# Encoder layers with latent attention, memory attention, gated convolution and Winograd-form projections

A Trainium2 kernel in Tile, and a series of changes to it. Each change is traced through the code, then its result is given.

The kernel runs encoder layers over 512 tokens of width 2048; each large projection in `group` is seven block products `P1` to `P7`, and `mm3` forms each product from high and low F32R halves. `Program` holds a list of steps with weight units: loads go out on `nc.sync` into eight `raw` tiles, accumulating loads go out on `nc.gpsimd`, and preparation turns a tile into `wh` and `wl` tiles ahead of the step that uses them. Larger results stay in 19 `slab` tiles, matmul results in `bank` tiles, and short rows in four `piece` tiles. Much work for the other engines is put in the first-in, first-out `pr.queue` with `pr.defer` and is forced by `pr.until` where an operand is needed. PE, SP and Pool keep the order of the code, and waits between engines follow from the tiles that are written and read.

## The inputs

The reference program's inputs, by name, type and shape:

~~~text
x: float32 [1, 512, 2048]
mem: float32 [1, 256, 2048]
positions: int32 [1, 512]
pre_norm_g: float32 [2, 2048]
w_in: float32 [2, 2048, 4928]
q_norm_g: float32 [2, 512]
w_uq: float32 [2, 512, 1536]
kv_norm_g: float32 [2, 256]
w_ukv: float32 [2, 256, 2048]
conv_w: float32 [2, 3, 512]
mem_norm_g: float32 [2, 2048]
w_mk: float32 [2, 2048, 512]
w_mv: float32 [2, 2048, 512]
w_o: float32 [2, 2048, 2048]
post_norm_g: float32 [2, 2048]
~~~

## The kernel

This version passes the check below. Parts that the changes do not touch are left out, as marked.

~~~python
import concourse.bass as bass
import concourse.tile as tile
from concourse import mybir
from concourse.masks import make_identity
F32 = mybir.dt.float32
F32R = mybir.dt.float32r
I32 = mybir.dt.int32
AF = mybir.ActivationFunctionType
ALU = mybir.AluOpType
AX = mybir.AxisListType
P = 128
D = 2048
S = 512
KT = D // P
NT = S // P
MT = 256
HEADS = 8
NOPE = 128
ROPE = 64
HALF = ROPE // 2
QR_ = 512
KVR = 256
EPS = 1e-6
O_Q, O_KV, O_PE = 0, 512, 768
O_GB, O_GC, O_XI, O_QM, O_G = 832, 1344, 1856, 2368, 2880
SC_MLA = 192 ** -0.5
SC_MEM = 128 ** -0.5
INV_FREQ = [
# ... lines 29 to 34 left out
def inv_two_pi_parts(n, bits=12):
    from fractions import Fraction
    pi = Fraction(3141592653589793238462643383279502884197169399375105820974944592307816406286209, 10 ** 78)
    rest = 1 / (2 * pi)
    parts = []
    for _ in range(n):
        e = 0
# ... lines 42 to 44 left out
        part = Fraction(m) / Fraction(2) ** e
        parts.append(float(part))
        rest -= part
    return parts
MAGIC = 1.5 * 2.0 ** 23
TWO_PI = 6.283185307179586
PI_DOWN = 3.1415925
RAW, PIECES, SLABS = 8, 4, 19
class Unit:
    def __init__(self, key, loads=None, more=None, sums=(), then=(), place=None, alloc=None, gain=None, parts=1):
        self.key = key
        self.loads = loads or {}
        self.more = more
        self.sums, self.then = sums, then
        self.place = place
        self.alloc = alloc
        self.gain = gain
        self.parts = parts
class Program:
    def __init__(self, nc, raw, hi, lo, ahead=2, loads_ahead=6, more_ahead=5):
        self.nc = nc
        self.pools = raw, hi, lo
        self.ahead, self.loads_ahead, self.more_ahead = ahead, loads_ahead, more_ahead
        self.steps = []
        self.early = 0
        self.queue = []
    def begin_loads(self, n):
        def f():
            self.early = n
            self.load(n)
        return f
    def begin_prep(self, n):
        return lambda: self.prep(n)
    def add(self, fn, units=(), room=0.0, ahead=None):
        self.steps.append((list(units), fn, room, self.ahead if ahead is None else ahead))
    def defer(self, cost, fn):
        self.queue.append((cost, fn))
    def until(self, there):
        while not there():
            self.queue.pop(0)[1]()
    def settle(self):
        while self.queue:
            self.queue.pop(0)[1]()
    def run(self):
# ... lines 89 to 107 left out
        def load(upto):
            upto = max(upto, self.early)
            while at["load"] < min(upto, len(seq)):
                u = seq[at["load"]]
                for key, srcs in u.loads.items():
                    t = u.place() if u.place else raw.tile([P, 1024], F32, tag="raw", name=f"wr{len(tiles)}")
                    off = 0
                    for src in srcs:
                        off = move(nc.sync, t, off, src)
                    tiles[key] = t[:, :off]
                at["load"] += 1
        def more(c):
            u = seq[c]
            move(nc.gpsimd, tiles[u.key], 0, u.more, accum_op=ALU.add)
        self.load = load
        def prep(upto):
            while at["prep"] < min(upto, len(seq)):
# ... lines 125 to 135 left out
                if u.alloc is None:
                    hi = hip.tile([P, 1024], F32R, tag="wh", name=f"wh{c}")
                    lo = lop.tile([P, 1024], F32R, tag="wl", name=f"wl{c}")
# ... lines 139 to 172 left out
def encoder(tc, x, xt, mem, memt, positions, columns, w_in, q_norm_g, w_uq, kv_norm_g, w_ukv,
# ... lines 174 to 178 left out
    def pool(name, bufs=1, **kw):
        return es.enter_context(tc.tile_pool(name=name, bufs=bufs, **kw))
# ... lines 181 to 191 left out
    G = {}
    n_id = [0]
    def nm(s):
        n_id[0] += 1
        return f"{s}_{n_id[0]}"
    def bank(name="ps", dt=F32):
        return banks.tile([P, 512], dt, tag="bank", name=nm(name))
    def slab(name, dt=F32):
        return slabs.tile([P, D], dt, tag="slab", name=nm(name))
    def scrap(name, w=512, dt=F32):
        return piece.tile([P, 512], dt, tag="piece", name=nm(name))[:, :w]
    def small(w=1, tag="st"):
        return stat.tile([P, w], F32, tag=tag, name=nm(tag))
    def mm3(ps, a, b, first, last, **kw):
        (ah, al), (bh, bl) = a, b
        nc.tensor.matmul(ps, ah, bh, start=first, stop=False, **kw)
        nc.tensor.matmul(ps, ah, bl, start=False, stop=False, **kw)
        nc.tensor.matmul(ps, al, bh, start=False, stop=last, **kw)
    def split_to(hi, lo, src):
        nc.scalar.copy(hi, src)
        nc.vector.tensor_tensor(lo, src, hi.bitcast(F32), op=ALU.subtract)
    def rsqrt_mean(ssq, n, w=1, more=EPS, on=None):
        ms = small(w, "ms")
        (on or nc.gpsimd).tensor_scalar(ms, ssq, 1.0 / n, more, op0=ALU.mult, op1=ALU.add)
# ... lines 216 to 218 left out
    def row(t, src):
        nc.sync.dma_start(t, src.partition_broadcast(P))
    def setup():
# ... lines 222 to 226 left out
        identr = const.tile([P, P], F32R, name="identr")
        nc.vector.tensor_copy(identr, ident)
        nc.scalar.copy(small(1, "ms"), G["onesr"][:, :1].bitcast(F32))
        mhalf = const.tile([P, 4], F32, name="mhalf")
        nc.gpsimd.memset(mhalf, -0.5)
        G.update(ident=identr.bitcast(F32), identr=identr, mhalf=mhalf, junk=const.tile([P, 512], mybir.dt.bfloat16, name="junk"))
        n = KT * depth
        cols = const.tile([P, 2 * n + 12 * depth], F32, name="cols")
# ... lines 235 to 239 left out
    def positions_load():
        pi = G["posi"] = const.tile([P, NT], I32, name="posi")
        with nc.allow_non_contiguous_dma("positions"):
            nc.sync.dma_start(pi, positions.rearrange("o (t p) -> p (o t)", p=P))
        G["inv"] = const.tile([P, HALF], F32, name="inv")
        row(G["inv"], inv_freq)
    def tables():
        n = NT * HALF
        v = {}
        def begin():
            v["scr"] = slab("ropescr").rearrange("p (i n) -> p i n", n=n)
            pf = const.tile([P, NT], F32, name="posf")
# ... lines 252 to 268 left out
        def wave(shift):
            def g():
                q, f, tot, c = (v["scr"][:, i, :] for i in (2, 3, 4, 5))
                name = "cos2" if shift else "sin2"
                dst = G[name] = const.tile([P, NT, 2, HALF], F32, name=name)
# ... lines 274 to 297 left out
    LEFT = {"P1": "A11", "P2": "A12", "P3": "S4", "P4": "A22", "P5": "S1", "P6": "S2", "P7": "S3"}
    class Left:
        def __init__(self, by_tokens):
            self.by_tokens = by_tokens
            self.ops = {}
        def split(self, name, p, src):
            t = self.ops[name, p] = slab(f"{name}{p}", F32R)
            c = src.shape[-1]
            split_to(t[:, :1024].rearrange("p (k c) -> p k c", c=c), t[:, 1024:].rearrange("p (k c) -> p k c", c=c), src)
        def there(self, name, kt, tt):
            return (name, tt if self.by_tokens else kt // 4) in self.ops
# ... lines 309 to 315 left out
        def put_off(fn, *args, **kw):
            pr.defer(1.2, lambda: fn(*args, **kw))
        def split(name, src):
            pr.defer(1.2, lambda: left.split(name, p, src))
# ... lines 320 to 327 left out
    def combine_turned(left, x):
        u = slab("sums").rearrange("p (a k c) -> p a k c", a=2, k=4)
        two = range(2)
        def views(p):
            return [x[h][g][:, 4 * p:4 * p + 4, :] for h in two for g in two]
        def split(name, p, src):
            pr.defer(1.2, lambda: left.split(name, p, src))
        def negated(name, p, src):
            t = left.ops[name, p] = slab(f"{name}{p}", F32R)
            hi, lo = (t[:, o:o + 1024].rearrange("p (k c) -> p k c", k=4) for o in (0, 1024))
            nc.scalar.activation(hi, src, AF.Copy, scale=-1.0)
            nc.vector.scalar_tensor_tensor(lo, src, -1.0, hi.bitcast(F32), op0=ALU.mult, op1=ALU.subtract)
        def sum_of(o, a, b, op):
            pr.defer(1.2, lambda: nc.vector.tensor_tensor(o, a, b, op=op))
        for p in two:
            a11, a12, a21, a22 = views(p)
            sum_of(u[:, p], a22, a21, ALU.subtract)
        for p in two:
            split("S1", p, u[:, p])
        for p in two:
            sum_of(u[:, p], u[:, p], views(p)[0], ALU.add)
        for p in two:
            pr.defer(1.2, lambda p=p: negated("S2", p, u[:, p]))
        for p in two:
            sum_of(views(p)[1], views(p)[1], u[:, p], ALU.subtract)
        for p in two:
            split("S4", p, views(p)[1])
        for p in two:
            sum_of(views(p)[2], views(p)[0], views(p)[2], ALU.subtract)
        for p in two:
            split("S3", p, views(p)[2])
        for p in two:
            split("A22", p, views(p)[3])
    HEAD = [["P1"], ["P2"], ["P5"], ["P6", "P3"], ["P7"], ["P4"]]
    FIRST = [["P1"], ["P2"], ["P5"], ["P6"], ["P3"], ["P7"], ["P4"]]
    STEADY = [["P1"], ["P5", "P2"], ["P6", "P3"], ["P7"], ["P4"]]
    SECOND = [["P2"], ["P1"], ["P5"], ["P6", "P3"], ["P7"], ["P4"]]
    LATE = [["P2"], ["P1"], ["P5", "P6", "P3"], ["P7"], ["P4"]]
    def group(left, key, w, block, slot, passes, final, hold=None, by_two=False, direct=None):
        bk = {}
        apart, late = passes is HEAD or passes is FIRST, passes is LATE
        onto = {"P4": "P6"} if apart else {"P6": "P1", "P7": "P1", "P4": "P1"}
        shared = late or passes is SECOND
        kept = []
        def place():
            if len(kept) % 2 == 0:
                kept.append(slab("B12"))
                return kept[-1][:, :1024]
            kept.append(None)
            return kept[-2][:, 1024:]
        def unit(q, c):
            def of(name, loads=(), more=None, sums=(), then=(), **kw):
                at = {"B11": (0, 0), "B12": (0, 1), "B21": (1, 0), "B22": (1, 1)}
                k = lambda n: (key, n, c)
                return Unit(k(name), {k(to): [block(*at[n], c)] for to, n in loads}, more and block(*at[more], c),
                            [(k(a), k(b)) for a, b in sums], [(k(a), k(b)) for a, b in then], **kw)
            if q == "P1":
                return of("P1" if apart else "T", [("P1" if apart else "T", "B11")])
            if q == "P2":
                return of("P2", [("P2", "B21")])
            if q == "P4":
                return of("T", more="B21", alloc=hold)
            if late:
                return {"P5": lambda: of("T", [("B12", "B12")], sums=[("T", "B12")], place=place),
                        "P6": lambda: of("T", [("B22", "B22")], sums=[("T", "B22")]),
                        "P3": lambda: of("B22", then=[("B12", "B22")]),
                        "P7": lambda: of("B12")}[q]()
            if passes is STEADY and q == "P5":
                return of("T", [("B12", "B12")], sums=[("T", "B12")])
            return {"P5": lambda: of("T", [("T", "B11")] if apart else [], more="B12"), "P6": lambda: of("T", more="B22"),
                    "P3": lambda: of("B22", [("B22", "B22")]), "P7": lambda: of("B22", more="B12")}[q]()
        plus = lambda o, a, b: nc.vector.tensor_tensor(o, a, b, op=ALU.add)
        def ended(q, tt):
            ps = bk[q][tt][:, :w]
            s = {(i, j): slot(i, j, tt) for i in range(2) for j in range(2)}
            if q == "P1":
                if apart:
                    nc.scalar.copy(s[1, 0], ps)
                elif passes is STEADY:
                    nc.scalar.copy(s[0, 0], ps)
                else:
# ... lines 409 to 445 left out
        def banks_for(q):
            if q in onto:
                bk[q] = bk[onto[q]]
            else:
                bk[q] = [bank(q), bank(q)]
        def products(q, c, tt, ops):
            hi, lo = (a.rearrange("p (j c) -> p j c", j=2) for a in ops)
            pr.until(lambda: left.there(LEFT[q], 2 * c, tt))
            chained = q in onto
            for j in range(2):
                mm3(bk[q][tt][:, :w], left.stationary(LEFT[q], 2 * c + j, tt), (hi[:, j, :], lo[:, j, :]),
                    c == 0 and j == 0 and not chained, c == 3 and j == 1, **({"skip_group_check": True} if chained else {}))
        def step(q, c):
            def f(*ops):
                if c == 0:
                    banks_for(q)
                for tt in range(2):
                    products(q, c, tt, ops[0])
                    if c == 3:
                        ended(q, tt)
            return f
        def two(q, c):
            def f(*ops):
                banks_for(q)
                for tt in range(2):
                    for d in range(2):
                        products(q, c + d, tt, ops[d])
            return f
        def whole(q):
            def f(*ops):
                banks_for(q)
                for tt in range(2):
                    for c in range(4):
                        products(q, c, tt, ops[c])
                    ended(q, tt)
# ... lines 481 to 500 left out
    def turned_load(h, g):
        X = G["X"][h][g] = slab("X").rearrange("p (k c) -> p k c", c=256)
        nc.sync.dma_start(X.rearrange("p k c -> p (k c)"), xt[h, g])
    def row_load(key, src, t):
        def f():
            G[key, t] = slab("rows")
            nc.sync.dma_start(G[key, t], src[t * P:(t + 1) * P, :])
        return f
    def row_squares(key, t, ssq):
        def f():
            rows = G.pop((key, t))
            if t % 2 == 0:
                G[key, "ssq"] = small(NT, "ssq4")
            nc.scalar.activation(rows, rows, AF.Square, accum_out=G[key, "ssq"][:, t % 2:t % 2 + 1])
            if t % 2:
                ms = G.pop((key, "ssq"))[:, :2]
                nc.vector.tensor_scalar(ms, ms, 1.0 / D, EPS, op0=ALU.mult, op1=ALU.add)
                nc.gpsimd.tensor_tensor(ssq, ms, G["mhalf"][:, :2], op=ALU.pow)
        return f
    def factor_row(name, ps, r):
        row = G[name] = scrap("row", 256)
        wide = scrap("wide", 256).rearrange("p (t c) -> p t c", c=P)
        nc.vector.tensor_copy(wide, r.rearrange("p (t o) -> p t o", o=1).broadcast_to([P, 2, P]))
        for t in range(2):
            nc.tensor.transpose(ps[:, t * P:(t + 1) * P], wide[:, t], G["ident"])
        nc.vector.tensor_copy(row, ps[:, :256])
    def turned_gain(h, g, a):
        X = G["X"][h][g]
        for k in range(4 * a, 4 * a + 4):
            nc.scalar.activation(X[:, k, :], X[:, k, :], AF.Copy, scale=G["g1_0"][:, 8 * g + k:8 * g + k + 1])
    def turned_both(h, g, ks):
        X = G["X"][h][g]
        for k in ks:
            nc.vector.scalar_tensor_tensor(X[:, k, :], X[:, k, :], G["g1_0"][:, 8 * g + k:8 * g + k + 1], G[f"rx{h}"],
                                           op0=ALU.mult, op1=ALU.mult)
    def turned_scale(h, g, p):
        X = G["X"][h][g][:, 4 * p:4 * p + 4, :]
        r = G[f"rx{h}"].rearrange("p (o c) -> p o c", o=1).broadcast_to([P, 4, 256])
        nc.vector.tensor_tensor(X, X, r, op=ALU.mult)
    def transpose_rows(l, t, src, quarters=range(4), on=None):
        if quarters[0] == 0:
            G[f"hT{t}"] = slab("hT").rearrange("p (k c) -> p k c", c=P)
        hT = G[f"hT{t}"]
        g = G[f"g1_{l}"].rearrange("p (k o) -> p k o", o=1)
        for q in quarters:
            ps = bank("hps")
            for j in range(4):
                nc.tensor.transpose(ps[:, j * P:(j + 1) * P], src[:, (4 * q + j) * P:(4 * q + j + 1) * P], G["ident"])
            if (on or (nc.vector if t < 2 else nc.scalar)) is nc.vector:
                nc.vector.tensor_tensor(hT[:, 4 * q:4 * q + 4, :], ps.rearrange("p (j c) -> p j c", j=4),
                                        g[:, 4 * q:4 * q + 4, :].broadcast_to([P, 4, P]), op=ALU.mult)
            else:
                for j in range(4):
                    nc.scalar.activation(hT[:, 4 * q + j, :], ps[:, j * P:(j + 1) * P], AF.Copy,
                                         scale=g[:, 4 * q + j, :])
    def left_half(tt, halves=(0, 1)):
        hT = G[f"hT{tt}"]
        for h in halves:
            G["left"].split(("A11", "A12")[h], tt, hT[:, 8 * h:8 * h + 8, :])
# ... lines 560 to 564 left out
    def projection(l):
        def block(cols, w):
            def f(h, j, c):
                r = h * 1024 + c * 256
                return w_in[l, r:r + 256, cols[j]:cols[j] + w].rearrange("(a p) c -> p a c", p=P)
            return f
        C = {}
        def own(*names):
            def f():
                for n in names:
                    C[n] = slab(n).rearrange("p (t c) -> p t c", t=NT)
            return f
        def slot_of(a, b):
            return lambda i, j, tt: C[(a, b)[j]][:, 2 * i + tt, :]
# ... lines 579 to 592 left out
        def own_lat():
            two = [slab("lat") for _ in range(2)]
            C["lat"] = [two[t // 2][:, (t % 2) * 1024:(t % 2) * 1024 + 832] for t in range(NT)]
        lat = lambda i, j, tt: C["lat"][2 * i + tt][:, j * 416:(j + 1) * 416]
        skip = lambda i, j, tt: None
        L = G["left"]
# ... lines 599 to 606 left out
        return C, gs, owns
    def mem_kt(kt, sl=slice(None)):
        return tuple(t.rearrange("p (k c) -> p k c", c=256)[:, kt % 8, sl] for t in G["mT"][kt // 8])
    def mem_steps(l):
        def unit(name, w, kp):
            return Unit((name, l, kp), {(name, l, kp): [w[kp * 256:(kp + 1) * 256, :].rearrange("(a p) c -> p a c", p=P)]},
                        parts=2 if (name, l, kp) == ("mk", 0, 0) else 1)
        def turned(kp):
            def place():
                if kp % 4 == 0:
                    G.setdefault("mT", []).append((slab("mH", F32R), slab("mL", F32R)))
                return tuple(t[:, (kp % 4) * 512:(kp % 4 + 1) * 512] for t in G["mT"][kp // 4])
            return Unit(("mT", l, kp), {("mT", l, kp): [memt[:, 2 * kp:2 * kp + 2, :]]}, alloc=place,
                        gain=lambda: [G[f"gm_{l}"][:, 2 * kp + a:2 * kp + a + 1] for a in range(2)])
        def keys(kp):
            def f(*ops):
                wk = ops[-1]
                if kp == 0:
                    G["mk"] = [bank("mk") for _ in range(4)]
                    G["mv"] = [bank("mv") for _ in range(2)]
                kh, kl = (a.rearrange("p (j c) -> p j c", j=2) for a in wk)
                for j in range(2):
                    for i in range(4):
                        mm3(G["mk"][i][:, :MT], (kh[:, j, i * P:(i + 1) * P], kl[:, j, i * P:(i + 1) * P]),
                            mem_kt(2 * kp + j), kp == 0 and j == 0, kp == 7 and j == 1)
            return f
        def values(kp):
            def f(wv):
                vh, vl = (a.rearrange("p (j c) -> p j c", j=2) for a in wv)
                for t in range(2):
                    for j in range(2):
                        mm3(G["mv"][t], mem_kt(2 * kp + j, slice(t * P, (t + 1) * P)), (vh[:, j, :], vl[:, j, :]),
                            kp == 0 and j == 0, kp == 7 and j == 1)
                if kp == 7:
                    G.pop("mT")
            return f
        return [s for kp in range(8) for s in ((keys(kp), [turned(kp)] * (l == 0) + [unit("mk", w_mk[l], kp)], 0.8),
                                               (values(kp), [unit("mv", w_mv[l], kp)], 0.8))]
    def kept_away(n, l):
        d = G[n + "d"] = dram.tile([P, D], F32, name=f"{n}d{l}")
        nc.gpsimd.dma_start(d, G.pop(n).rearrange("p a b c -> p (a b c)").bitcast(F32))
    def values_out(l):
        vm = G["Vm"] = slab("Vm", F32R).rearrange("p (s t c) -> p s t c", s=2, t=2)
        for t in range(2):
            r = G["rm"][:, t:t + 1]
            nc.scalar.activation(vm[:, 0, t, :], G["mv"][t], AF.Copy, scale=r)
            nc.vector.scalar_tensor_tensor(vm[:, 1, t, :], G["mv"][t], r, vm[:, 0, t, :].bitcast(F32),
                                           op0=ALU.mult, op1=ALU.subtract)
        kept_away("Vm", l)
    def keys_out(l):
        km = G["Km"] = slab("Km", F32R).rearrange("p (s i c) -> p s i c", s=2, i=4)
        for i in range(4):
            ks = scrap("ks", MT)
            nc.vector.tensor_tensor(ks, G["mk"][i][:, :MT], G["rm_row"], op=ALU.mult)
            split_to(km[:, 0, i, :], km[:, 1, i, :], ks)
        kept_away("Km", l)
    def mem_turned_steps(l):
        st = {}
        def unit(q):
            def place():
                if q % 2 == 0:
                    st[q // 2] = slab("mHL", F32R)
                return tuple(st[q // 2][:, o:o + 512] for o in ((q % 2) * 512, 1024 + (q % 2) * 512))
            return Unit(("mT", l, q), {("mT", l, q): [memt[:, 2 * q:2 * q + 2, :]]}, alloc=place,
                        gain=lambda: [G[f"gm_{l}"][:, 2 * q + a:2 * q + a + 1] for a in range(2)])
        def step(q):
            def f(ops):
                if q % 2:
                    c = (q % 4 - 1) * 512
                    for i in range(2):
                        nc.gpsimd.dma_start(G["mTd"][2 * (q // 4) + i, :, c:c + 1024],
                                            st[q // 2][:, i * 1024:(i + 1) * 1024].bitcast(F32))
            return f
        return [(step(q), [unit(q)]) for q in range(8)]
    def mem_reload(h):
        two = slab("mH", F32R), slab("mL", F32R)
        for i in range(2):
            nc.gpsimd.dma_start(two[i], G["mTd"][2 * h + i])
        G.setdefault("mT", []).append(two)
    def mem_fetch():
        for n, k in (("Km", 4), ("Vm", 2)):
            t = slab(n, F32R)
            nc.gpsimd.dma_start(t, G[n + "d"])
            G[n] = t.rearrange("p (s i c) -> p s i c", s=2, i=k)
    def turn4(view, j, dst=None):
        ps = bank("tps")
        for t in range(NT):
            nc.tensor.transpose(ps[:, t * P:(t + 1) * P], view(t)[:, j * P:(j + 1) * P], G["ident"])
        return ps
    def y_slab(k):
        if k not in G["ys"]:
            G["ys"][k] = slab("y").rearrange("p (j c) -> p j c", j=4)
        return G["ys"][k]
    def gate_turn(j, view, c):
        def f():
            ps = turn4(view, c)
            nc.scalar.activation(y_slab(j // 4)[:, j % 4, :], ps, AF.Silu)
        return f
    def conv_turn(l, c, C):
        def f():
            u = turn4(lambda t: C["gc"][:, t, :], c)
            y, w = y_slab(2)[:, c, :], G[f"cw{l}"]
            nc.vector.tensor_scalar_mul(y, u, w[:, 1, c:c + 1])
            nc.vector.scalar_tensor_tensor(y[:, 1:], u[:, :S - 1], w[:, 0, c:c + 1], y[:, 1:], op0=ALU.mult, op1=ALU.add)
            nc.vector.scalar_tensor_tensor(y[:, :S - 1], u[:, 1:], w[:, 2, c:c + 1], y[:, :S - 1],
                                           op0=ALU.mult, op1=ALU.add)
            g = turn4(lambda t: C["gb"][:, t, :], c)
            nc.vector.tensor_tensor(y, y, g, op=ALU.mult)
        return f
    def qm_turn(j, C):
        def f():
            if j == 0:
                G["Qm"] = tuple(slab(n, F32R).rearrange("p (i c) -> p i c", i=4) for n in ("QmH", "QmL"))
            ps = turn4(lambda t: C["qm"][:, t, :], j)
            hi, lo = G["Qm"][0][:, j, :], G["Qm"][1][:, j, :]
            nc.scalar.activation(hi, ps, AF.Copy, scale=SC_MEM)
            nc.vector.scalar_tensor_tensor(lo, ps, SC_MEM, hi.bitcast(F32), op0=ALU.mult, op1=ALU.subtract)
        return f
    def normalise(views, n, gain, by=None):
        junk = scrap("junk", n)
        ssq = small(NT, "ssq4")
# ... lines 728 to 732 left out
        def times(t, v):
            return lambda: nc.vector.scalar_tensor_tensor(v, v, r[:, t:t + 1], gain, op0=ALU.mult, op1=ALU.mult)
        for t, v in enumerate(views):
            pr.defer(0.7, times(t, v))
    def latents_rows(l):
        G["grow"] = scrap("growq"), scrap("growk", KVR)
        row(G["grow"][0], q_norm_g[l])
        row(G["grow"][1], kv_norm_g[l])
# ... lines 741 to 770 left out
    def latent_turn(l, tag, j):
        def f():
            if j == 0:
                pr.until(lambda: G.get("normalised") == l)
                if tag == "cq":
                    G["cq"] = tuple(slab(n, F32R).rearrange("p (k c) -> p k c", c=S) for n in ("cqH", "cqL"))
                else:
                    both = slab("ckv", F32R).rearrange("p (s k c) -> p s k c", s=2, k=2)
                    G["ckv"] = both[:, 0], both[:, 1]
            views = G["q" if tag == "cq" else "kv"]
            ps = turn4(lambda t: views[t], j)
            H, L = G[tag]
            split_to(H[:, j, :], L[:, j, :], ps)
        return f
    def q_rope_steps(l):
        wl = w_uq[l].rearrange("(a p) (h c) -> p a h c", p=P, c=NOPE + ROPE)
        st = {}
        def unit(kp):
            return Unit(("qr", l, kp), {("qr", l, kp): [wl[:, 2 * kp + a, :, NOPE:] for a in range(2)]})
        def products(kp):
            def f(ch):
                hi, lo = (a.rearrange("p (j c) -> p j c", j=2) for a in ch)
                cH, cL = G["cq"]
                if kp == 0:
                    st["ps"] = [bank("qr") for _ in range(NT)]
                for t in range(NT):
                    sl = slice(t * P, (t + 1) * P)
                    for j in range(2):
                        k = 2 * kp + j
                        mm3(st["ps"][t], (cH[:, k, sl], cL[:, k, sl]), (hi[:, j, :], lo[:, j, :]), k == 0, k == 3)
# ... lines 801 to 813 left out
        def rot(t):
            def g():
                mr = rotate(t, raw_p.tile([P, 1024], F32, tag="raw", name=nm("rm")))
                qs = st["qs", t] = raw_p.tile([P, 1024], F32R, tag="raw", name=nm("qs")).rearrange(
# ... lines 818 to 833 left out
        return ([(products(kp), [unit(kp)]) for kp in range(2)], [(rot(t), []) for t in range(NT)],
                [(turn(t), []) for t in range(NT)])
    def qkv_steps(l, pair, st):
        wl = w_uq[l].rearrange("(a p) (h c) -> p a h c", p=P, c=NOPE + ROPE)
        wkv = w_ukv[l].rearrange("(a p) c -> p a c", p=P)
# ... lines 839 to 841 left out
        def two(name):
            return slab(name, F32R).rearrange("p (s i c) -> p s i c", s=2, i=2)
# ... lines 844 to 884 left out
    def head_iters(j, rope, src, keys):
        kts = keys // P
        st = {}
        def score(t):
            def g():
                QH, QL, KH, KL = src()[0]
# ... lines 891 to 919 left out
        def av(b):
            def g():
                if b == 0:
                    st["o"] = bank("o")
                VH, VL = src()[1]
                PT = st.pop(("PT", b))
# ... lines 926 to 933 left out
    def mla_head(h, st):
        i = h % 2
        def src():
            Q, K, V = st["Q"], st["K"], st["V"]
            ds = slice(i * P, (i + 1) * P)
            return (Q[:, 0, i], Q[:, 1, i], K[:, 0, i], K[:, 1, i]), (lambda k: V[:, 0, k, ds], lambda k: V[:, 1, k, ds])
        return head_iters(h, h, src, S)
    def mem_head(i):
        def src():
            Q, K, V = G["Qm"], G["Km"], G["Vm"]
# ... lines 944 to 947 left out
    def pipeline(its, between, alone):
        n = len(its)
        for k in range(max(n + 6, max(between) + 1)):
            if k < n:
                add(*its[k][0])
            for s in between.get(k, ()):
                add(*s)
            for b in range(n):
                if k == b + 3 - (b % 2 if alone <= b < n - 4 else 0):
                    add(its[b][1])
            if 0 <= k - 5 < n and its[k - 5][2]:
                add(its[k - 5][2])
    def spread(n, steps, start=0.0):
        out = {}
        for k, s in enumerate(steps):
            out.setdefault(int(n * start + k * n * (1 - start) / len(steps)), []).append(s)
        return out
    def mixer(l, C, gates, pair2, tail):
        prods, rot, turn = q_rope_steps(l)
        add(mem_fetch)
        put([(g, []) for g in gates[:4]], prods[:1], [(g, []) for g in gates[4:]], prods[1:])
        sts = [{} for _ in range(4)]
        qkv = qkv_steps(l, 0, sts[0])
        add(*rot[0])
        fill = []
        for t in range(NT):
            fill += [qkv[t]] + ([rot[t + 1]] if t + 1 < NT else []) + [turn[t]]
        its = [it for i in range(4) for it in mem_head(i)]
        m = len(its)
        between = spread(m, fill + qkv[4:])
        for pair in range(4):
            for i in range(2):
                its += mla_head(2 * pair + i, sts[pair])
            nxt = tail if pair == 3 else spread(6 if pair == 2 else 8, qkv_steps(l, pair + 1, sts[pair + 1]))
            if pair == 2:
                nxt.update(pair2)
            if pair < 2 and l + 1 < depth:
                turned = turned if pair else mem_turned_steps(l + 1)
                for k in range(4):
                    nxt.setdefault(2 * k + 1, []).append(turned[4 * pair + k])
            for k, v in nxt.items():
                between[m + 8 * pair + k] = v
        pipeline(its, between, m)
    def y_blocks(p):
        ys = G["ys"]
        a, b = ys[p], ys[2 + p]
        return a[:, :, :256], b[:, :, :256], a[:, :, 256:], b[:, :, 256:]
    def out_proj(l):
        last = l == depth - 1
        st = {"n": [0] * NT, "og": {}, "ssq": {}}
        def og(t):
            if t not in st["og"]:
                st["og"][t] = slab("og")
                st["ssq"][t] = small(4, f"ssqo{t}")
            return st["og"][t]
        def gains(g):
            def f():
                for j in range(2):
                    st["g", g, j] = scrap("g2")
                    nc.gpsimd.dma_start(st["g", g, j], post_norm_g[l, (2 * g + j) * 512:(2 * g + j + 1) * 512]
                                        .partition_broadcast(P))
            return f
        def block(g):
            def f(h, j, c):
                r = h * 1024 + c * 256
                k = (2 * g + j) * 512
                return w_o[l, r:r + 256, k:k + 512].rearrange("(a p) c -> p a c", p=P)
            return f
        def slot(g):
            return lambda i, j, tt: og(2 * i + tt)[:, (2 * g + j) * 512:(2 * g + j + 1) * 512]
# ... lines 1018 to 1024 left out
        def fin(g):
            def f(i, j, tt, ps=None):
                t, k = 2 * i + tt, 2 * g + j
                cs = slice(k * 512, (k + 1) * 512)
                def scale():
                    o = st["og"][t][:, cs]
                    src = o if ps is None else ps
                    nc.scalar.activation(G["junk"], src, AF.Square, accum_out=st["ssq"][t][:, k:k + 1])
                    st["n"][t] += 1
                    if st["n"][t] == 4:
                        factor(t)
                    nc.vector.tensor_tensor(o, src, st["g", g, j], op=ALU.mult)
                    if last and t == NT - 1 and st["n"][t] == 3:
                        sums = st["ssq"][t]
                        pre = st["pre"] = small(1, "pre")
                        nc.vector.tensor_reduce(pre, sums[:, :2], axis=AX.X, op=ALU.add)
                        nc.vector.tensor_tensor(pre, pre, sums[:, 3:], op=ALU.add)
                        nc.vector.tensor_scalar(pre, pre, 1.0 / D, EPS, op0=ALU.mult, op1=ALU.add)
                    if st["n"][t] == 4:
                        residual(l, st, t)
                if ps is None:
                    pr.defer(0.7, scale)
                else:
                    if last and g == 1:
                        pr.until(lambda: st["n"][t] == 3)
                    scale()
            return f
        def fetch(t):
            def f():
                st.setdefault("x", {})[t] = slab("xr")
                nc.gpsimd.dma_start(st["x"][t], G["src"][t * P:(t + 1) * P, :])
# ... lines 1056 to 1067 left out
    def residual(l, st, t):
# ... lines 1069 to 1088 left out
            def scale():
                for h in halves:
                    nc.scalar.activation(og[:, h], xt[:, h], AF.Copy, scale=r)
                G[f"hs{t}"] = og
# ... lines 1093 to 1099 left out
        if not last:
            pr.defer(0.0, norm)
    def warm(n):
        ps = bank("warm")
        for k in range(n):
            nc.tensor.matmul(ps[:, (k % 4) * P:(k % 4 + 1) * P], G["onesr"], G["onesr"], start=True, stop=True)
    def put(*passes):
        for steps in passes:
            for s in steps:
                add(*s)
    def weave(steps, extra, every, n=1):
        out, extra = [], list(extra)
        for k, s in enumerate(steps):
            out.append(s)
            if (k + 1) % every == 0:
                out += extra[:n]
                extra = extra[n:]
        return out + extra
    first = ExitStack()
    add(lambda: first.enter_context(tc.manual_schedule(
        engines={mybir.EngineType.DVE, mybir.EngineType.Activation})))
    add(setup)
    G["X"] = [[None, None], [None, None]]
    add(pr.begin_loads(5))
    add(row_load("x", x[0], 0))
    add(pr.begin_loads(8))
    add(row_load("x", x[0], 1))
    add(lambda: warm(37))
    G["src"], G["dst"] = x[0], None
    for l in range(depth):
        G["left"] = L = Left(l > 0)
        C, gs, owns = projection(l)
        def use(L=L):
            G["left"] = L
            G["ys"] = {}
        ms = mem_steps(l)
        if l == 0:
            add(use)
            both = const.tile([P, 6], F32, name="factors")
            rx, rm = both[:, :4], both[:, 4:]
            G["rm"] = rm
            def row_of(h):
                return lambda: factor_row(f"rx{h}", bank("fps"), rx[:, 2 * h:2 * h + 2])
            def left_part(h, g, p):
                return lambda: G["left"].split(("A11", "A12")[g], p, G["X"][h][g][:, 4 * p:4 * p + 4, :])
            def gain(h, g, a):
                return lambda: turned_gain(h, g, a)
            def scaled(h, g, p):
                return lambda: turned_scale(h, g, p)
            def load(h, g):
                return lambda: turned_load(h, g)
            xr = [(row_load("x", x[0], t), row_squares("x", t, rx[:, t - t % 2:t - t % 2 + 2])) for t in range(NT)]
            mr = [(row_load("m", mem[0], t), row_squares("m", t, rm)) for t in range(2)]
            beside = {
                1: [load(0, 0)], 3: [xr[0][1], load(0, 1)], 5: [xr[1][1], mr[0][0]], 6: [mr[1][0]], 7: [gain(0, 0, 0)],
                8: [gain(0, 0, 1), row_of(0)], 9: [scaled(0, 0, 0)], 10: [left_part(0, 0, 0), gain(0, 1, 0)],
                11: [scaled(0, 0, 1), gain(0, 1, 1)], 12: [left_part(0, 0, 1)], 13: [scaled(0, 1, 0), mr[0][1], xr[2][0]],
                14: [left_part(0, 1, 0)], 15: [scaled(0, 1, 1), mr[1][1], xr[3][0]],
            }
            for n in range(16):
                put(ms[n:n + 1])
                for f in beside.get(n, ()):
                    add(f)
        else:
            put(ms[:1])
            add(use)
            for n in range(8):
# ... lines 1167 to 1173 left out
                    add(lambda t=t: right_half(t - 2))
                put(ms[2 * n + 1:2 * n + 3])
                if n == 0:
                    add(lambda: mem_reload(1))
        (a, b), (a1, b1) = gs[0][:2], gs[1][:2]
        add(owns[0])
        if l == 0:
            put(a[:1])
            add(left_part(0, 1, 1))
            add(load(1, 0))
            put(a[1:2])
            add(load(1, 1))
            put(a[2:3])
            add(lambda: values_out(0))
            add(xr[2][1])
            put(a[3:])
            add(lambda: factor_row("rm_row", G["mk"][1][:, MT:], G["rm"]))
            def row_away():
                G["rmd"] = dram.tile([P, MT], F32, name="rmd")
                nc.gpsimd.dma_start(G["rmd"], G["rm_row"])
            add(row_away)
            add(xr[3][1])
            put(b[:1])
            add(lambda: keys_out(0))
            add(first.close)
            put(b[1:2])
            add(row_of(1))
            for g in (1, 0):
                for k in range(0, 8, 2):
                    add(lambda g=g, k=k: pr.defer(1.0, lambda: turned_both(1, g, (k, k + 1))))
            add(lambda: pr.defer(0.0, lambda: combine_turned(G["left"], G["X"])))
            put(b[2:])
        else:
            def row_back():
                G["rm_row"] = scrap("row", 256)
                nc.gpsimd.dma_start(G["rm_row"], G["rmd"])
            add(row_back)
            put(a[:1])
            add(lambda: values_out(1))
            put(a[1:2])
            add(lambda: keys_out(1))
            put(a[2:])
        if l == 0:
            add(positions_load)
        else:
            put(b)
        add(owns[1])
        put(a1, b1)
        put(*gs[0][2:])
        if l == 0:
            add(tables)
        put(*gs[1][2:])
        add(owns[2])
        put(gs[2][0])
        conv = [(conv_turn(l, c, C), []) for c in range(4)]
        put(weave(gs[2][1] + gs[2][2], conv, 2), *gs[2][3:])
        add(owns[3])
        put(*gs[3])
        add(owns[4])
        add(lambda l=l: latents_rows(l))
        g4 = [s for steps in gs[4] for s in steps]
        put(g4[:2])
        add(lambda l=l, C=C: latents_begin(l, C))
        put(g4[2:8])
        add(lambda C=C: k_rope(C))
        put(g4[8:16])
        lat = [latent_turn(l, "cq", j) for j in range(4)] + [latent_turn(l, "ckv", j) for j in range(2)] + [k_rope_turn]
        gm = lambda t, C=C: C["gm"][:, t, :]
        more = [(f, []) for f in lat + [qm_turn(j, C) for j in range(4)] + [gate_turn(12 + j, gm, j) for j in range(4)]]
        put(weave(g4[16:], more[:12], 2, 2))
        put(more[12:])
        gates = [gate_turn(j, lambda t, C=C, j=j: C["ga0" if j < 4 else "ga1"][:, t, :], j % 4) for j in range(8)]
        G["left"] = Y = Left(False)
        g0, g1, gains, fetch = out_proj(l)
        def low(p):
            return lambda: G["left"].split("A12", p, G["ys"][2 + p][:, :, :256])
        def use_y(Y=Y):
            G["left"] = Y
        def sums(p):
            def f():
                a, b = G["ys"][p], G["ys"][2 + p]
                left = G["left"]
                pr.defer(1.2, lambda: left.split("A11", p, a[:, :, :256]))
                pr.defer(1.2, lambda: left.split("A22", p, b[:, :, 256:]))
                combine(left, p, a[:, :, :256], b[:, :, :256], a[:, :, 256:], b[:, :, 256:])
            return f
        last_pair = {0: [(sums(0), []), g0[0][0]], 1: [g0[0][1]], 2: [g0[0][2]], 3: [g0[0][3]],
                     4: [g1[0][0]], 8: [g1[0][1]], 9: [g1[0][2]], 10: [g1[0][3]]}
        if l + 1 < depth:
            add(lambda: G.update(mTd=dram.tile([4, P, D], F32, name="mTd")))
        mixer(l, C, gates, {6: [(use_y, []), (low(0), [])], 7: [(low(1), [])]}, last_pair)
        add(sums(1))
        add(gains(0))
        put(*g0[1:])
        def route(l=l):
            if l == depth - 1:
                G["src"], G["dst"] = G["dst"], out[0]
            else:
                G["src"], G["dst"] = x[0], dram.tile([S, D], F32, name="xs")
# ... lines 1273 to 1276 left out
        for t in range(3):
            add(fetch(t))
            put(g1[2][3 * t + 3:3 * t + 6])
        if l + 1 < depth:
            add(lambda: mem_reload(0))
        put(g1[3][:1])
        add(fetch(3))
        put(g1[3][1:], g1[4])
        if l + 1 == depth:
            add(pr.settle)
    with tc.manual_schedule(engines={mybir.EngineType.PE, mybir.EngineType.SP, mybir.EngineType.Pool}):
        pr.run()
    es.close()
_INS = ["positions", "w_in", "q_norm_g", "w_uq", "kv_norm_g", "w_ukv", "w_mk", "w_mv", "w_o", "post_norm_g"]
def kernel(**inputs):
# ... lines 1292 to 1303 left out
    for name, a in given.items():
        a = np.ascontiguousarray(a)
        arrays[f"in_{name}_dram"] = a
        args[name] = nc.dram_tensor(f"in_{name}_dram", a.shape, mybir.dt.from_np(a.dtype), kind="ExternalInput").ap()
    out = nc.dram_tensor("out_0_dram", (1, S, D), F32, kind="ExternalOutput").ap()
# ... lines 1309 to 1313 left out
~~~

## The check

Each version is built for the chip and then run in the instruction-level simulator with its race detector on. The run must end, and the outputs must be finite and agree with the reference within bounds. A version can fail by a data race (a PSUM bank conflict among them), a semaphore race, a deadlock, NaN or inf, wrong values, a read of memory that it has not written, or a refusal by the build. The simulator fills memory that was never written with NaN and refuses most reads of bytes that still belong to an earlier tile. Tile gives a tile its slot at its first write; tiles of one tag take their slots in the order in which the code first writes them, while other ready work may be reordered; a deadlock over slots is found when the kernel is built.

## Change 1, to the kernel above

~~~diff
--- before.py
+++ after.py
@@ -528,11 +528,6 @@
         X = G["X"][h][g]
         for k in range(4 * a, 4 * a + 4):
             nc.scalar.activation(X[:, k, :], X[:, k, :], AF.Copy, scale=G["g1_0"][:, 8 * g + k:8 * g + k + 1])
-    def turned_both(h, g, ks):
-        X = G["X"][h][g]
-        for k in ks:
-            nc.vector.scalar_tensor_tensor(X[:, k, :], X[:, k, :], G["g1_0"][:, 8 * g + k:8 * g + k + 1], G[f"rx{h}"],
-                                           op0=ALU.mult, op1=ALU.mult)
     def turned_scale(h, g, p):
         X = G["X"][h][g][:, 4 * p:4 * p + 4, :]
         r = G[f"rx{h}"].rearrange("p (o c) -> p o c", o=1).broadcast_to([P, 4, 256])
@@ -661,23 +656,15 @@
             split_to(km[:, 0, i, :], km[:, 1, i, :], ks)
         kept_away("Km", l)
     def mem_turned_steps(l):
-        st = {}
-        def unit(q):
-            def place():
-                if q % 2 == 0:
-                    st[q // 2] = slab("mHL", F32R)
-                return tuple(st[q // 2][:, o:o + 512] for o in ((q % 2) * 512, 1024 + (q % 2) * 512))
-            return Unit(("mT", l, q), {("mT", l, q): [memt[:, 2 * q:2 * q + 2, :]]}, alloc=place,
-                        gain=lambda: [G[f"gm_{l}"][:, 2 * q + a:2 * q + a + 1] for a in range(2)])
         def step(q):
             def f(ops):
-                if q % 2:
-                    c = (q % 4 - 1) * 512
-                    for i in range(2):
-                        nc.gpsimd.dma_start(G["mTd"][2 * (q // 4) + i, :, c:c + 1024],
-                                            st[q // 2][:, i * 1024:(i + 1) * 1024].bitcast(F32))
+                for i in range(2):
+                    nc.gpsimd.dma_start(G["mTd"][2 * (q // 2) + i, :, (q % 2) * 1024:(q % 2 + 1) * 1024],
+                                        ops[i].bitcast(F32))
             return f
-        return [(step(q), [unit(q)]) for q in range(8)]
+        return [(step(q), [Unit(("mT", l, q), {("mT", l, q): [memt[:, 4 * q:4 * q + 4, :]]},
+                                gain=lambda q=q: [G[f"gm_{l}"][:, 4 * q + a:4 * q + a + 1] for a in range(4)])])
+                for q in range(4)]
     def mem_reload(h):
         two = slab("mH", F32R), slab("mL", F32R)
         for i in range(2):
@@ -981,10 +968,6 @@
             nxt = tail if pair == 3 else spread(6 if pair == 2 else 8, qkv_steps(l, pair + 1, sts[pair + 1]))
             if pair == 2:
                 nxt.update(pair2)
-            if pair < 2 and l + 1 < depth:
-                turned = turned if pair else mem_turned_steps(l + 1)
-                for k in range(4):
-                    nxt.setdefault(2 * k + 1, []).append(turned[4 * pair + k])
             for k, v in nxt.items():
                 between[m + 8 * pair + k] = v
         pipeline(its, between, m)
@@ -1124,7 +1107,7 @@
     add(row_load("x", x[0], 0))
     add(pr.begin_loads(8))
     add(row_load("x", x[0], 1))
-    add(lambda: warm(37))
+    add(lambda: warm(44))
     G["src"], G["dst"] = x[0], None
     for l in range(depth):
         G["left"] = L = Left(l > 0)
@@ -1153,8 +1136,8 @@
             beside = {
                 1: [load(0, 0)], 3: [xr[0][1], load(0, 1)], 5: [xr[1][1], mr[0][0]], 6: [mr[1][0]], 7: [gain(0, 0, 0)],
                 8: [gain(0, 0, 1), row_of(0)], 9: [scaled(0, 0, 0)], 10: [left_part(0, 0, 0), gain(0, 1, 0)],
-                11: [scaled(0, 0, 1), gain(0, 1, 1)], 12: [left_part(0, 0, 1)], 13: [scaled(0, 1, 0), mr[0][1], xr[2][0]],
-                14: [left_part(0, 1, 0)], 15: [scaled(0, 1, 1), mr[1][1], xr[3][0]],
+                11: [scaled(0, 0, 1), gain(0, 1, 1)], 12: [left_part(0, 0, 1)], 13: [scaled(0, 1, 0), mr[0][1], load(1, 0)],
+                14: [left_part(0, 1, 0)], 15: [scaled(0, 1, 1), mr[1][1], load(1, 1)],
             }
             for n in range(16):
                 put(ms[n:n + 1])
@@ -1180,29 +1163,32 @@
         if l == 0:
             put(a[:1])
             add(left_part(0, 1, 1))
-            add(load(1, 0))
+            add(xr[2][0])
             put(a[1:2])
-            add(load(1, 1))
-            put(a[2:3])
+            add(lambda: factor_row("rm_row", G["mk"][1][:, MT:], G["rm"]))
             add(lambda: values_out(0))
-            add(xr[2][1])
-            put(a[3:])
-            add(lambda: factor_row("rm_row", G["mk"][1][:, MT:], G["rm"]))
             def row_away():
                 G["rmd"] = dram.tile([P, MT], F32, name="rmd")
                 nc.gpsimd.dma_start(G["rmd"], G["rm_row"])
             add(row_away)
+            add(xr[3][0])
+            put(a[2:3])
+            add(lambda: keys_out(0))
+            put(a[3:])
+            add(first.close)
+            put(b[:1])
+            add(xr[2][1])
+            put(b[1:2])
             add(xr[3][1])
-            put(b[:1])
-            add(lambda: keys_out(0))
-            add(first.close)
-            put(b[1:2])
+            for g in range(2):
+                for k in range(2):
+                    add(lambda g=g, k=k: pr.defer(0.0, gain(1, 1 - g, k)))
+            put(b[2:])
             add(row_of(1))
             for g in (1, 0):
-                for k in range(0, 8, 2):
-                    add(lambda g=g, k=k: pr.defer(1.0, lambda: turned_both(1, g, (k, k + 1))))
+                for k in range(2):
+                    add(lambda g=g, k=k: pr.defer(1.2, scaled(1, g, k)))
             add(lambda: pr.defer(0.0, lambda: combine_turned(G["left"], G["X"])))
-            put(b[2:])
         else:
             def row_back():
                 G["rm_row"] = scrap("row", 256)
@@ -1228,7 +1214,12 @@
         conv = [(conv_turn(l, c, C), []) for c in range(4)]
         put(weave(gs[2][1] + gs[2][2], conv, 2), *gs[2][3:])
         add(owns[3])
-        put(*gs[3])
+        if l + 1 < depth:
+            add(lambda: G.update(mTd=dram.tile([4, P, D], F32, name="mTd")))
+            for k, steps in enumerate(gs[3]):
+                put(steps, mem_turned_steps(l + 1)[k:k + 1])
+        else:
+            put(*gs[3])
         add(owns[4])
         add(lambda l=l: latents_rows(l))
         g4 = [s for steps in gs[4] for s in steps]
@@ -1259,8 +1250,6 @@
             return f
         last_pair = {0: [(sums(0), []), g0[0][0]], 1: [g0[0][1]], 2: [g0[0][2]], 3: [g0[0][3]],
                      4: [g1[0][0]], 8: [g1[0][1]], 9: [g1[0][2]], 10: [g1[0][3]]}
-        if l + 1 < depth:
-            add(lambda: G.update(mTd=dram.tile([4, P, D], F32, name="mTd")))
         mixer(l, C, gates, {6: [(use_y, []), (low(0), [])], 7: [(low(1), [])]}, last_pair)
         add(sums(1))
         add(gains(0))
~~~

The change reorders the first layer's `X` and `rows` work, lengthens `warm`, and writes `mTd` from four wider units placed after successive passes of `gs[3]`. Two things are to be checked: whether the units' `raw` tiles find free slots among the eight while `gs[3]` keeps tiles across its passes, and whether all four units fill `mTd` in the layout that `mem_reload` reads.

`RAW, PIECES, SLABS = 8, 4, 19` gives tag `raw` eight slots. Each product in `group` has four units, one raw tile per load. Key `T` starts from `B11` and is used until `P4`, `of("T", more="B21", alloc=hold)`: four slots. `P3` loads `[("B22", "B22")]` into four more, and `P7`, `of("B22", more="B12")`, takes them again. Behind the pass with `P3`, 4 + 4 = 8 slots are held; that pass is the third in `STEADY` and the fourth in `HEAD` and `SECOND`, and `put(steps, mem_turned_steps(l + 1)[k:k + 1])` sets a unit exactly there. Its load needs a ninth.

A slot returns only when `P7` or `P4` is prepared. `P7` units carry no `alloc`, so they write `wh` and `wl`; the inserted unit writes the same tags and stands first in them. Its `wh` waits for its load, the load for a `raw` slot, the slot for `P7`'s preparation, and that preparation for the inserted unit's `wh`. The circle is closed.

The layout itself is right: `2 * (q // 2) + i` and `(q % 2) * 1024` over four units give eight blocks of 1024 columns, which fill the four rows of 2048. The build stops over the slots.

Verdict: it deadlocks.

Result: the version deadlocked.

~~~text
DeadlockException: Deadlock detected!
Tile wr90_2759 (needed by I-2760, InstDMACopy from kernel.py::106) is waiting for a slot of tag 'raw' of pool 'raw' (bufs=8); all of that tag's slots are held by wr72_2348, wr73_2366, wr74_2384, wr75_2402, wr86_2633, wr87_2669, wr88_2705, wr89_2750.
If the tiles on a line above must be live at the same time, raise bufs= for their tag or give some of them another tag.
  line 1298, in kernel: with tile.TileContext(nc) as tc:
~~~

## Change 2, to the kernel above

~~~diff
--- before.py
+++ after.py
@@ -528,11 +528,6 @@
         X = G["X"][h][g]
         for k in range(4 * a, 4 * a + 4):
             nc.scalar.activation(X[:, k, :], X[:, k, :], AF.Copy, scale=G["g1_0"][:, 8 * g + k:8 * g + k + 1])
-    def turned_both(h, g, ks):
-        X = G["X"][h][g]
-        for k in ks:
-            nc.vector.scalar_tensor_tensor(X[:, k, :], X[:, k, :], G["g1_0"][:, 8 * g + k:8 * g + k + 1], G[f"rx{h}"],
-                                           op0=ALU.mult, op1=ALU.mult)
     def turned_scale(h, g, p):
         X = G["X"][h][g][:, 4 * p:4 * p + 4, :]
         r = G[f"rx{h}"].rearrange("p (o c) -> p o c", o=1).broadcast_to([P, 4, 256])
@@ -661,23 +656,15 @@
             split_to(km[:, 0, i, :], km[:, 1, i, :], ks)
         kept_away("Km", l)
     def mem_turned_steps(l):
-        st = {}
-        def unit(q):
-            def place():
-                if q % 2 == 0:
-                    st[q // 2] = slab("mHL", F32R)
-                return tuple(st[q // 2][:, o:o + 512] for o in ((q % 2) * 512, 1024 + (q % 2) * 512))
-            return Unit(("mT", l, q), {("mT", l, q): [memt[:, 2 * q:2 * q + 2, :]]}, alloc=place,
-                        gain=lambda: [G[f"gm_{l}"][:, 2 * q + a:2 * q + a + 1] for a in range(2)])
         def step(q):
             def f(ops):
-                if q % 2:
-                    c = (q % 4 - 1) * 512
-                    for i in range(2):
-                        nc.gpsimd.dma_start(G["mTd"][2 * (q // 4) + i, :, c:c + 1024],
-                                            st[q // 2][:, i * 1024:(i + 1) * 1024].bitcast(F32))
+                for i in range(2):
+                    nc.gpsimd.dma_start(G["mTd"][2 * (q // 2) + i, :, (q % 2) * 1024:(q % 2 + 1) * 1024],
+                                        ops[i].bitcast(F32))
             return f
-        return [(step(q), [unit(q)]) for q in range(8)]
+        return [(step(q), [Unit(("mT", l, q), {("mT", l, q): [memt[:, 4 * q:4 * q + 4, :]]},
+                                gain=lambda q=q: [G[f"gm_{l}"][:, 4 * q + a:4 * q + a + 1] for a in range(4)])])
+                for q in range(4)]
     def mem_reload(h):
         two = slab("mH", F32R), slab("mL", F32R)
         for i in range(2):
@@ -981,10 +968,6 @@
             nxt = tail if pair == 3 else spread(6 if pair == 2 else 8, qkv_steps(l, pair + 1, sts[pair + 1]))
             if pair == 2:
                 nxt.update(pair2)
-            if pair < 2 and l + 1 < depth:
-                turned = turned if pair else mem_turned_steps(l + 1)
-                for k in range(4):
-                    nxt.setdefault(2 * k + 1, []).append(turned[4 * pair + k])
             for k, v in nxt.items():
                 between[m + 8 * pair + k] = v
         pipeline(its, between, m)
@@ -1153,8 +1136,8 @@
             beside = {
                 1: [load(0, 0)], 3: [xr[0][1], load(0, 1)], 5: [xr[1][1], mr[0][0]], 6: [mr[1][0]], 7: [gain(0, 0, 0)],
                 8: [gain(0, 0, 1), row_of(0)], 9: [scaled(0, 0, 0)], 10: [left_part(0, 0, 0), gain(0, 1, 0)],
-                11: [scaled(0, 0, 1), gain(0, 1, 1)], 12: [left_part(0, 0, 1)], 13: [scaled(0, 1, 0), mr[0][1], xr[2][0]],
-                14: [left_part(0, 1, 0)], 15: [scaled(0, 1, 1), mr[1][1], xr[3][0]],
+                11: [scaled(0, 0, 1), gain(0, 1, 1)], 12: [left_part(0, 0, 1)], 13: [scaled(0, 1, 0), mr[0][1], load(1, 0)],
+                14: [left_part(0, 1, 0)], 15: [scaled(0, 1, 1), mr[1][1], load(1, 1)],
             }
             for n in range(16):
                 put(ms[n:n + 1])
@@ -1180,29 +1163,32 @@
         if l == 0:
             put(a[:1])
             add(left_part(0, 1, 1))
-            add(load(1, 0))
+            add(xr[2][0])
             put(a[1:2])
-            add(load(1, 1))
-            put(a[2:3])
+            add(lambda: factor_row("rm_row", G["mk"][1][:, MT:], G["rm"]))
             add(lambda: values_out(0))
-            add(xr[2][1])
-            put(a[3:])
-            add(lambda: factor_row("rm_row", G["mk"][1][:, MT:], G["rm"]))
             def row_away():
                 G["rmd"] = dram.tile([P, MT], F32, name="rmd")
                 nc.gpsimd.dma_start(G["rmd"], G["rm_row"])
             add(row_away)
+            add(xr[3][0])
+            put(a[2:3])
+            add(lambda: keys_out(0))
+            put(a[3:])
+            add(first.close)
+            put(b[:1])
+            add(xr[2][1])
+            put(b[1:2])
             add(xr[3][1])
-            put(b[:1])
-            add(lambda: keys_out(0))
-            add(first.close)
-            put(b[1:2])
+            for g in range(2):
+                for k in range(2):
+                    add(lambda g=g, k=k: pr.defer(0.0, gain(1, 1 - g, k)))
+            put(b[2:])
             add(row_of(1))
             for g in (1, 0):
-                for k in range(0, 8, 2):
-                    add(lambda g=g, k=k: pr.defer(1.0, lambda: turned_both(1, g, (k, k + 1))))
+                for k in range(2):
+                    add(lambda g=g, k=k: pr.defer(1.2, scaled(1, g, k)))
             add(lambda: pr.defer(0.0, lambda: combine_turned(G["left"], G["X"])))
-            put(b[2:])
         else:
             def row_back():
                 G["rm_row"] = scrap("row", 256)
@@ -1228,7 +1214,12 @@
         conv = [(conv_turn(l, c, C), []) for c in range(4)]
         put(weave(gs[2][1] + gs[2][2], conv, 2), *gs[2][3:])
         add(owns[3])
-        put(*gs[3])
+        if l + 1 < depth:
+            add(lambda: G.update(mTd=dram.tile([4, P, D], F32, name="mTd")))
+            turned = mem_turned_steps(l + 1)
+            put(turned[:2], *gs[3], turned[2:])
+        else:
+            put(*gs[3])
         add(owns[4])
         add(lambda l=l: latents_rows(l))
         g4 = [s for steps in gs[4] for s in steps]
@@ -1259,8 +1250,6 @@
             return f
         last_pair = {0: [(sums(0), []), g0[0][0]], 1: [g0[0][1]], 2: [g0[0][2]], 3: [g0[0][3]],
                      4: [g1[0][0]], 8: [g1[0][1]], 9: [g1[0][2]], 10: [g1[0][3]]}
-        if l + 1 < depth:
-            add(lambda: G.update(mTd=dram.tile([4, P, D], F32, name="mTd")))
         mixer(l, C, gates, {6: [(use_y, []), (low(0), [])], 7: [(low(1), [])]}, last_pair)
         add(sums(1))
         add(gains(0))
~~~

The change loads `X` for `h = 1` earlier, splits `turned_both` into deferred gains and scales, and fills `mTd` from four wider units around `gs[3]`. Two things are to be checked: whether the new order of first writes to `slab` tiles always leaves one of the 19 slots to be freed, and whether every deferred gain and scale of `X` precedes its use in `combine_turned`.

Up to `keys_out(0)`, tag `slab` receives four `x` rows, two `m` rows, four `X`, four `mT`, four of `A11` and `A12`, `Vm` and `Km`: 20 first writes. `row_squares` reads the first two `x` rows and both `m` rows for the last time at `beside` 3, 5, 13 and 15, ahead of `xr[2][0]`, so at most 16 of 19 are held. In `combine_turned`, `sums` and `X[0][1]` end with `S4`, and `X[0][0]` and `X[1][0]` with `S3`. At `A22` there remain 14 left slabs, `X[1][1]` and three outputs of two groups: 18. Every release stands earlier than the write that needs it.

`settle` and `until` both take `self.queue.pop(0)`. Four gains cover `k` 0 to 7 of `X[1][1]` and `X[1][0]`; then step `row_of(1)` makes `rx1`, after `xr[3][1]` has filled `rx[:, 2:4]`; then four scales are queued, and `combine_turned` last. So each block is multiplied by both factors first.

The wide units stand outside `gs[3]`, `turned[:2]` before it and `turned[2:]` after it, so no load of theirs waits for a slot that a later unit of `gs[3]` frees, and they write both halves of all four `mTd` rows ahead of `mem_reload`.

Verdict: it passes the check.

Result: the version passed the check.

## Change 3, on top of change 2

~~~diff
--- before.py
+++ after.py
@@ -1216,8 +1216,8 @@
         add(owns[3])
         if l + 1 < depth:
             add(lambda: G.update(mTd=dram.tile([4, P, D], F32, name="mTd")))
-            turned = mem_turned_steps(l + 1)
-            put(turned[:2], *gs[3], turned[2:])
+            for k, steps in enumerate(gs[3]):
+                put(steps, mem_turned_steps(l + 1)[k:k + 1])
         else:
             put(*gs[3])
         add(owns[4])
~~~

The change places one `mem_turned_steps` unit after each of the first four passes of `gs[3]`, where two units stood before the group and two after it. Two things are to be checked: whether the `raw` tiles that `gs[3]` holds from pass to pass leave a slot for each inserted unit's load, and whether the passes of `gs[3]` are enough to place all four units that fill `mTd`.

The loads of `gs[3]` and of the inserted units share tag `raw`, eight slots, in the order of the units. `T`, loaded from `B11`, stays in four tiles because `P4` is still `of("T", more="B21", alloc=hold)`. `P3` fills four tiles with `B22`, and `P7` is `of("B22", more="B12")` on those tiles. After the pass that holds `P3`, the third of `STEADY` and the fourth of `HEAD` and `SECOND`, all eight are taken, and the new `put` places a unit there, ahead of `P7` and `P4`.

That unit's load therefore waits for a slot, which only the preparation of `P7` or `P4` gives back. A `P7` unit has no `alloc`, so it needs `wh` and `wl` tiles, and a tag's tiles are first written in code order: the inserted unit's `wh` first. That `wh` cannot be written before the unit's own load has landed. Load waits for slot, slot for `P7`, `P7` for `wh`, `wh` for load.

The number of passes is no obstacle: the shortest list has five entries, slices `[k:k + 1]` for `k` 0 to 3 name all four units, and `step` keeps no state between the repeated `mem_turned_steps` calls. The build is already stopped by the slots.

Verdict: it deadlocks.

Result: the version deadlocked.

~~~text
DeadlockException: Deadlock detected!
Tile wr90_2752 (needed by I-2753, InstDMACopy from kernel.py::106) is waiting for a slot of tag 'raw' of pool 'raw' (bufs=8); all of that tag's slots are held by wr72_2341, wr73_2359, wr74_2377, wr75_2395, wr86_2626, wr87_2662, wr88_2698, wr89_2743.
If the tiles on a line above must be live at the same time, raise bufs= for their tag or give some of them another tag.
  line 1298, in kernel: with tile.TileContext(nc) as tc:
~~~

## Change 4, on top of change 2

~~~diff
--- before.py
+++ after.py
@@ -1205,21 +1205,16 @@
             put(b)
         add(owns[1])
         put(a1, b1)
-        put(*gs[0][2:])
+        put(*gs[l == 0][2:])
         if l == 0:
             add(tables)
-        put(*gs[1][2:])
+        put(*gs[l > 0][2:])
         add(owns[2])
         put(gs[2][0])
         conv = [(conv_turn(l, c, C), []) for c in range(4)]
         put(weave(gs[2][1] + gs[2][2], conv, 2), *gs[2][3:])
         add(owns[3])
-        if l + 1 < depth:
-            add(lambda: G.update(mTd=dram.tile([4, P, D], F32, name="mTd")))
-            turned = mem_turned_steps(l + 1)
-            put(turned[:2], *gs[3], turned[2:])
-        else:
-            put(*gs[3])
+        put(*gs[3])
         add(owns[4])
         add(lambda l=l: latents_rows(l))
         g4 = [s for steps in gs[4] for s in steps]
@@ -1250,6 +1245,8 @@
             return f
         last_pair = {0: [(sums(0), []), g0[0][0]], 1: [g0[0][1]], 2: [g0[0][2]], 3: [g0[0][3]],
                      4: [g1[0][0]], 8: [g1[0][1]], 9: [g1[0][2]], 10: [g1[0][3]]}
+        if l + 1 < depth:
+            add(lambda: G.update(mTd=dram.tile([4, P, D], F32, name="mTd")))
         mixer(l, C, gates, {6: [(use_y, []), (low(0), [])], 7: [(low(1), [])]}, last_pair)
         add(sums(1))
         add(gains(0))
~~~

The change swaps the first layer's remaining `gs[0]` and `gs[1]` passes, takes the `mem_turned_steps` units from around `gs[3]`, and creates `mTd` just before `mixer`. Two things are to be checked: whether the tiles and banks held by both groups allow `gs[1]` to finish before `gs[0]`, and whether every part of `mTd` is written before `mem_reload` reads it.

With `l == 0`, `gs[l == 0][2:]` is `gs[1][2:]` and `gs[l > 0][2:]` is `gs[0][2:]`; in later layers the indices are 0 and 1. Both tails stand behind `put(a1, b1)`, so the first two passes of each group are already listed. Each `group` call has its own `bk` and its own keys `(key, n, c)`, so the exchange hands no bank or tile of one group to the other. Neither tail touches `mTd`.

`mTd` is made by `dram.tile([4, P, D], F32, name="mTd")` just before `mixer`. The only DMA with `G["mTd"]` as its destination is inside `step` of `mem_turned_steps`. In the version it starts from, `mixer` no longer places these steps; their one use was `put(turned[:2], *gs[3], turned[2:])`, which the diff replaces with `put(*gs[3])`. The function now has no caller, so writes to `mTd` number zero.

At the end of the first layer `mem_reload(0)` issues `nc.gpsimd.dma_start(two[i], G["mTd"][2 * h + i])`. Its first source, `mTd[0]`, is 128 × 2048 elements, none of them written, and the simulator holds NaN in all. Whatever a chip's DRAM holds there, it is not the scaled `memt`, so the memory operand is wrong there too.

Verdict: it produces NaN or inf.

Result: the version produced NaN or inf.

~~~text
NonfiniteError: mTd_3706 has 262144 nan elements, 100%
~~~
